# A change to a kernel

A Trainium2 kernel in raw Bass. Each change is traced through the code before it is run; then its result is given, and at the end why.

## The inputs

From the reference program:

~~~python
D_MODEL = 1024
BATCH = 1
SEQ = 256
DEPTH = 1
DEC_BATCH = 8
DEC_SEQ = 1
PAST_LEN = 1024
PAGE_SIZE = 128
HEAD_DIM = 64
NSA_HEADS = 8
NSA_GROUPS = 2
NSA_HPG = NSA_HEADS // NSA_GROUPS
CMP_BLK = 32
CMP_STRIDE = 16
SEL_BLK = 64
N_SEL = 16
WINDOW = 512
MOBA_HEADS = 8
MOBA_BLK = 256
MOBA_TOPK = 3
N_BUCKETS = 32
MAX_DISTANCE = 1024
PEER_HEADS = 8
PEER_N_KEYS = 128
PEER_HALF = 128
PEER_TOPK = 16
N_EXPERTS = PEER_N_KEYS * PEER_N_KEYS
NSA_QB = 64
MOBA_QB = 16
PEER_BLK = 256
DN_ALPHA = (2 * DEPTH) ** 0.25
DN_BETA = (8 * DEPTH) ** -0.25
LN_EPS = 1e-5
NEG = -1e30
SPLIT_SIZES = (NSA_HEADS * HEAD_DIM, 4 * NSA_GROUPS * HEAD_DIM, 2 * NSA_GROUPS * HEAD_DIM,
               3 * NSA_HEADS, MOBA_HEADS * HEAD_DIM, 2 * MOBA_HEADS * HEAD_DIM, 2 * D_MODEL)
N_IN = sum(SPLIT_SIZES)
kernel_name = 'hybrid_nsa_moba_peer_step'
_drawn_inputs = setup_inputs
def setup_inputs(seed: int = 0) -> dict:
    key = jax.random.key(seed)
    ks = jax.random.split(key, 24)
    f32 = jnp.float32
    n_pages = PAST_LEN // PAGE_SIZE
    n_pool = (DEC_BATCH * n_pages * 5) // 4
    win_len = min(WINDOW, PAST_LEN)
    def nrm(k, shape, scale):
        return jax.random.normal(k, shape, f32) * scale
    page_table = jax.random.permutation(ks[5], n_pool)[:DEC_BATCH * n_pages].reshape(DEC_BATCH, n_pages).astype(jnp.int32)
    return {
        'x_prompt': nrm(ks[0], (BATCH, SEQ, D_MODEL), 1.0),
        'x_sample': nrm(ks[1], (DEC_BATCH, DEC_SEQ, D_MODEL), 1.0),
        'cache_nsa': nrm(ks[2], (DEPTH, n_pool, PAGE_SIZE, 4, NSA_GROUPS, HEAD_DIM), 1.0),
        'cache_moba': nrm(ks[3], (DEPTH, n_pool, PAGE_SIZE, 2, MOBA_HEADS, HEAD_DIM), 1.0),
        'state_nsa_win': nrm(ks[4], (DEPTH, DEC_BATCH, win_len, 2, NSA_GROUPS, HEAD_DIM), 1.0),
        'page_table': page_table,
        'w_in': nrm(ks[6], (DEPTH, D_MODEL, N_IN), D_MODEL ** -0.5),
        'nsa_cmp_pe': nrm(ks[7], (DEPTH, 2, CMP_BLK, HEAD_DIM), 0.02),
        'nsa_cmp_w': nrm(ks[8], (DEPTH, 2, CMP_BLK, HEAD_DIM, HEAD_DIM), (CMP_BLK * HEAD_DIM) ** -0.5),
        'w_branch_a': nrm(ks[9], (DEPTH, NSA_HEADS * HEAD_DIM, D_MODEL), (NSA_HEADS * HEAD_DIM) ** -0.5),
        'w_branch_b': nrm(ks[10], (DEPTH, MOBA_HEADS * HEAD_DIM, D_MODEL), (MOBA_HEADS * HEAD_DIM) ** -0.5),
        'w_out': nrm(ks[11], (DEPTH, D_MODEL, D_MODEL), DN_BETA * D_MODEL ** -0.5),
        'ln1_g': 1.0 + nrm(ks[12], (DEPTH, D_MODEL), 0.02),
        'ln1_b': nrm(ks[13], (DEPTH, D_MODEL), 0.02),
        'peer_wq': nrm(ks[14], (DEPTH, D_MODEL, PEER_HEADS * 2 * PEER_HALF), D_MODEL ** -0.5),
        'peer_keys': nrm(ks[15], (DEPTH, PEER_HEADS, 2, PEER_N_KEYS, PEER_HALF), PEER_HALF ** -0.5),
        'peer_u': nrm(ks[16], (DEPTH, N_EXPERTS, D_MODEL), D_MODEL ** -0.5),
        'peer_v': nrm(ks[17], (DEPTH, N_EXPERTS, D_MODEL), DN_BETA),
        'ln2_g': 1.0 + nrm(ks[18], (DEPTH, D_MODEL), 0.02),
        'ln2_b': nrm(ks[19], (DEPTH, D_MODEL), 0.02),
        'rel_bias': nrm(ks[20], (N_BUCKETS, NSA_HEADS + MOBA_HEADS), 0.5),
    }
def setup_inputs(seed=0):
    import zlib
    import numpy as np
    out = dict(_drawn_inputs(seed))
    spreads = {}
    factors = {'nsa_cmp_pe': 3.829, 'ln2_g': 2.91, 'ln2_b': 2.842}
    for name, (base, spread) in spreads.items():
        noise = np.random.default_rng([zlib.crc32(name.encode()), seed]).standard_normal(out[name].shape)
        drawn = base * np.exp(spread * noise) if base else spread * noise
        out[name] = jnp.asarray(drawn.astype(out[name].dtype))
    for name, factor in factors.items():
        out[name] = (out[name] * factor).astype(out[name].dtype)
    return out
~~~

## The kernel

This version passes the check below. Parts that the changes do not touch are left out, as marked.

~~~python
import math
from contextlib import ExitStack
import concourse.bass as bass
from concourse import mybir
F32 = mybir.dt.float32
U32 = mybir.dt.uint32
I32 = mybir.dt.int32
ALU = mybir.AluOpType
ACT = mybir.ActivationFunctionType
AXX = mybir.AxisListType.X
P = 128
D = 1024
KD = D // P
TP = 256
NB = 8
T = TP + NB
HD = 64
NPAIR = 4
PAST = 1024
PAGE = 128
NPG = PAST // PAGE
NCMP_P = TP // 16 - 1
NCMP_D = PAST // 16 - 1
NEG = -1e30
SCALE = HD ** -0.5
ALPHA = 2.0 ** 0.25
EPS = 1e-5
ROWS = NB * 8
TOPK = 16
NH = 8
T_QA, T_QB, T_KC, T_VC, T_KS, T_VS, T_KW, T_VW, T_KB, T_VB, T_GATE, T_MRG = 0, 4, 8, 9, 10, 11, 12, 13, 14, 18, 22, 23
NT_IN = T_MRG + 16
KV0 = T_KC
NKV = T_GATE - T_KC
W_CONV = T_MRG
W_MRG = W_CONV + 2
W_BRANCH = W_MRG + 16
W_OUT = W_BRANCH + 8
W_Q = W_OUT + 8
NW = W_Q + 16
RING = 8
PGRING = 3
PGW = 640
STRIP = 32
STRIPS = P // STRIP
UNROLL = 2
GROUPS = 8
HEAD_T = 2
SLOTS = 8
TURN_G = SLOTS // UNROLL
TURN0 = (0, P // 8, P // 4)
TURNS = P // 4 + 1
FIRST_AT = {2: 4, 3: 5, 8: 6, 10: 7, 19: 8, 20: 9, 22: 10, 25: 11, 28: 12, 30: 13, 33: 14, 36: 15}
OTHERS_AT = {16: 0, 17: 1, 18: 2, 21: 3, 24: 4, 26: 5, 29: 6, 32: 7, 35: 8, 37: 9, 38: 10, 40: 11, 41: 12, 42: 13, 44: 14, 45: 15}
ITEM_HEADS = 6
BRANCH_BANK = (4, 6, 2, 4, 6, 2, 0, 4)
C_ID = 0
C_ONE = C_ID + P
C_MASKC = C_ONE + P
C_HM = C_MASKC + 2
C_GSUM = C_HM + 8
C_SELB = C_GSUM + ROWS
C_IDX = C_SELB + 8
C_DIAG = C_IDX + 16
C_MM = C_DIAG + 8
C_MN = C_MM + 512
C_JS = C_MN + P
C_ZJ = C_JS
C_ZE = C_ZJ + 60
C_M24 = C_ZE + 15
C_B24 = C_M24 + 8
C_KRED = C_B24 + 3
C_HMM = C_KRED + 8
C_SELM = C_HMM + 8
NCONST = C_SELM + 8
def ring_slots():
    slots, before, loads, last, count = [], [], [], {}, {}
    for n in range(NW):
        if W_OUT <= n < W_Q:
# ... lines 80 to 82 left out
            continue
        slot = n % RING if n < W_MRG else (n - W_MRG) % PGRING if n < W_BRANCH else (n - W_BRANCH + PGRING) % RING
        if n >= W_BRANCH and n - W_BRANCH < RING and slot >= PGRING:
            last[slot] = None
        slots.append(slot)
# ... lines 88 to 92 left out
W_SLOT, W_BEFORE, W_LOADS = ring_slots()
def found(tt, h):
    if tt == 0:
        return h + 1
    return NH + 1 if isinstance(h, int) and h == 0 else h + (NH + 2)
FOUND_S = NH + 2
ROWS_S = NB * NH
class Chain:
    def __init__(self, eng, sem):
        self.eng, self.sem, self.base, self.off = eng, sem, 0, 0
    def __call__(self, ins):
        self.off += 1
        ins.then_inc(self.sem, 1)
        self.eng.wait_ge(self.sem, self.base + self.off)
    def loose(self, ins):
        self.off += 1
        ins.then_inc(self.sem, 1)
    def settle(self):
        self.eng.wait_ge(self.sem, self.base + self.off)
    def enter(self, i, per, first=0):
        self.start, self.per = self.base + self.off, per
        self.base, self.off = i * per + (self.start - first * per), 0
    def leave(self, turns):
        assert self.off == self.per, (self.off, self.per)
        self.base, self.off = 0, self.start + turns * self.per
def hybrid_layer(nc, a):
    ctx = ExitStack()
    with ctx:
        def sb(name, shape, dt=F32):
            return ctx.enter_context(nc.sbuf_tensor(name, shape, dt))
        def sem(name):
            return ctx.enter_context(nc.semaphore(name))
        cst = sb("cst", [P, NCONST])
        x_n = sb("x_n", [P, 3, D])
        xT_r = sb("xT_r", [P, KD * T])
        feat_r = sb("feat_r", [P, NT_IN * T])
        kv_n = sb("kv_n", [P, 2, NKV, P])
        ring = sb("ring", [P, RING, D])
        big = sb("big", [P, 16384])
        pg_r = sb("pg_r", [P, NPG * PGW])
        ps = ctx.enter_context(nc.psum_tensor("ps", [P, 8, 512], F32))
# ... lines 134 to 139 left out
        feat = feat_r[:, :].rearrange("p (n t) -> p n t", t=T)
        xT = xT_r[:, :].rearrange("p (k t) -> p k t", t=T)
        ct = big[:, :].rearrange("p (a c g i n) -> p a c g i n", c=2, g=2, n=8, i=8)
        bias_p = pg_r[:, 0:4096].rearrange("p (h k) -> p h k", h=16)
        pages = ring[:, PGRING:RING, :].rearrange("p a b -> p (a b)").rearrange("p (g c) -> p g c", g=NPG)
        pages2 = pg_r[:, :].rearrange("p (g c) -> p g c", g=NPG)
        vpages = (pages, pages2)
        xT2_flat = feat_r[:, T_KC * T:(T_KC + KD) * T]
        xT2 = xT2_flat.rearrange("p (k t) -> p k t", t=T)
        o_n = big[:, 0:2048].rearrange("p (t h d) -> p t h d", t=2, h=16)
        qz = big[:, 2048:3072].rearrange("p (m r t) -> p m r t", m=2, r=2)
# ... lines 151 to 167 left out
        mT = feat_r[:, 8 * T:16 * T].rearrange("p (k t) -> p k t", t=T)
        oT = feat_r[:, 0:KD * T].rearrange("p (k t) -> p k t", t=T)
        kc_dk = sb("kc_dk", [P, NB * NCMP_D])
        bc_keep = sb("bc_keep", [P, 240])
# ... lines 172 to 180 left out
        dev1 = sb("dev1", [P, 2, 3])
        lnT = sb("lnT", [P, 2, KD])
        vc_dT = xT_r[:, 0:NB * NCMP_D]
        kcx = feat_r[:, T_MRG * T:T_MRG * T + 576].rearrange("p (c g k) -> p c g k", c=2, g=2)
        other = x_flat[:, NKV * P:NKV * P + 2 * NB * NCMP_D].rearrange("p (c b n) -> p c b n", c=2, b=NB)
        other_p = x_flat[:, 2816:2850].rearrange("p (c n) -> p c n", c=2)
        qbd_m = xT_r[:, 0:NB * P].rearrange("p (b j r) -> p b j r", b=NB, j=NPAIR)
        qa_r = sb("qa_r", [P, NB * ROWS])
        qbd_a = qa_r[:, :].rearrange("p (b r) -> p b r", b=NB)
# ... lines 190 to 195 left out
        h_rep = feat_r[:, 8192:9216]
        early = xT[:, :, P:2 * P]
        kv_flat = kv_n[:, :, :, :].rearrange("p t n c -> p (t n c)")
        diag = kv_flat[:, 0:2048].rearrange("p (g s k) -> p g s k", g=GROUPS, s=UNROLL)
# ... lines 200 to 217 left out
        alpha_id = qa_r[:, 0:P]
        ln_rows = pg_r[:, 0:4096].rearrange("p (n d) -> p n d", n=4)
        gk = sb("gk", [P, 3, P])
        eidx = sb("eidx", [P, 3, P], U32)
        idx_r = sb("idx_r", [P, 2, SLOTS], U32)
        dots = sb("dots", [P, GROUPS, UNROLL])
        gel = sb("gel", [P, GROUPS, UNROLL])
        wts = sb("wts", [P, GROUPS, UNROLL])
        gk_s = sb("gk_s", [P, 8])
        eidx_s = sb("eidx_s", [P, 8], U32)
        uv_rows = big[:, :].rearrange("p (s c) -> p s c", s=SLOTS)
        h_scr = nc.dram_tensor("h_scr", (NB, D), F32).ap()
        g_scr = nc.dram_tensor("g_scr", (NB, P), F32).ap()
        e_scr = nc.dram_tensor("e_scr", (NB, P), U32).ap()
        s_scr = nc.dram_tensor("s_scr", (NB, NH * 256), F32).ap()
        cst_in, pt_in, xT_in, x_in = (sem(n) for n in ("cst_in", "pt_in", "xT_in", "x_in"))
        pe_in = sem("pe_in")
        w_in = [sem(f"w_in{i}") for i in range(RING)]
        w_used = sem("w_used")
        bias_in, biasd_in = sem("bias_in"), sem("biasd_in")
        proj_sb, gates_sb = sem("proj_sb"), sem("gates_sb")
        kvt_mm, kvt_v, kvt_a = sem("kvt_mm"), sem("kvt_v"), sem("kvt_a")
        ct_in, cta_in, kcx_sb, comp_sb, vct_mm, vct_sb = (
            sem(n) for n in ("ct_in", "cta_in", "kcx_sb", "comp_sb", "vct_mm", "vct_sb"))
        qza_sb, qzb_sb, qk_mm, s_sb_, mx_sb, exp_sb, tp_mm, pt_v, pt_a, pv_mm, o_sb = (
            sem(n) for n in ("qza_sb", "qzb_sb", "qk_mm", "s_sb", "mx_sb", "exp_sb", "tp_mm", "pt_v", "pt_a", "pv_mm", "o_sb"))
        qz_zero = sem("qz_zero")
        oT_mm, oT_v = sem("oT_mm"), sem("oT_v")
        winpg_in = sem("winpg_in")
        kv_in = [sem("kv_in0"), sem("kv_in1")]
        kv_used = [sem("kv_used0"), sem("kv_used1")]
        vp_in = [[sem(f"vp_in{s}{q}") for q in range(4)] for s in range(2)]
        vp_used = [sem(f"vp_used{q}") for q in range(4)]
# ... lines 251 to 269 left out
        MRG_AHEAD = 4
        MRG_BANK = [(3, 4, 3)[i] if i < 3 else i % 2 for i in range(16)]
        EXP_AFTER = (0, 0, 1, 1)
        MRG_BEHIND = [(4,), (5, 6), (7,), (8, 9), (10,), (11, 12), (13,), (14, 15)]
# ... lines 274 to 280 left out
        def kind_of(s):
            return ("cmp", "sel", "win", "moba")[s]
        def load_segment(eng, g, landed):
            page = eng.value_load(ptab[0:1, bass.ds(g, 1)], min_val=0, max_val=79)
            eng.dma_start(big[:, :].rearrange("p (g k) -> p g k", k=2 * PAGE)[:, bass.ds(g, 1), :],
                          a["pack_cmp"][bass.ds(page, 1), :, :].rearrange("a p k -> p a k")).then_inc(landed, 16)
        def load_values(eng, places, b):
            if b == 0:
                for half in range(2):
                    eng.wait_ge(kv_used[half], NB)
            if b == 1:
                eng.wait_ge(kev_sb, 2)
            for q in places:
                if b >= 2:
                    eng.wait_ge(vp_used[q], b - 1)
                for g in range(2):
                    page = eng.value_load(ptab[0:1, b * NPG + 2 * q + g:b * NPG + 2 * q + g + 1], min_val=0, max_val=79)
                    eng.dma_start(vpages[b % 2][:, 2 * q + g:2 * q + g + 1, :],
                                  a["pack_kv"][1, bass.ds(page, 1), :, :].rearrange("a p c -> p a c")).then_inc(vp_in[b % 2][q], 16)
        @block.sync
        def _(sp):
            sp.dma_start(xT_r[:, :], a["xT"]).then_inc(xT_in, 16)
            def weight(n):
                if W_BEFORE[n] is not None:
                    sp.wait_ge(w_used, W_BEFORE[n] + 1)
                sp.dma_start(ring[:, W_SLOT[n], :], a["wall"][n]).then_inc(w_in[W_SLOT[n]], 16)
            for n in range(RING):
                weight(n)
            sp.dma_start(cst[:, :], a["consts"]).then_inc(cst_in, 16)
            turns = W_MRG // RING
            with sp.Fori(1, turns) as it:
                for j in range(RING):
                    sp.wait_ge(w_used, it * RING + (j + 1 - RING))
                    sp.dma_start(ring[:, j:j + 1, :], a["wall"][bass.ds(it * RING + j, 1), :, :].rearrange("a p c -> p a c")
                                 ).then_inc(w_in[j], 16)
            for n in range(turns * RING, W_MRG):
                weight(n)
            sp.wait_ge(pt_in, 16)
            sp.wait_ge(w_used, W_CONV)
            def load_chunk(which, b, first_page, buf, uses):
                if uses is not None:
                    sp.wait_ge(kv_used[buf], uses)
                for g in range(4):
                    page = sp.value_load(ptab[0:1, bass.ds(b * NPG + (first_page + g), 1)], min_val=0, max_val=79)
                    sp.dma_start(pages[:, buf * 4 + g:buf * 4 + g + 1, :],
                                 a["pack_kv"][which, bass.ds(page, 1), :, :].rearrange("a p c -> p a c")).then_inc(kv_in[buf], 16)
            for half in range(2):
                if half == 0:
                    load_chunk(0, 0, 0, 0, None)
                    sp.dma_start(a["win_sample"][:, 0:511, :], a["win_state"][:, 1:512, :]).then_inc(out_w, 16)
                    sp.wait_ge(w_used, W_MRG)
                    load_chunk(0, 1, 0, 1, None)
                    for n in range(W_MRG, W_MRG + PGRING):
                        weight(n)
                with sp.Fori(1 - half, NB // 2) as i:
                    for r in range(2):
                        load_chunk(0, i * 2 + r, 4 * half, r, i + NB // 2 * half)
            sp.wait_ge(s_sb_, 4 * NPAIR - 1)
            sp.dma_start(xT2_flat, a["xT"]).then_inc(xT_in, 16)
            load_values(sp, (0, 2), 0)
            load_values(sp, (0, 2), 1)
            for n in range(W_MRG + PGRING, W_MRG + MRG_AHEAD + PGRING):
                weight(n)
            for b in range(2, NB):
                load_values(sp, (0, 2), b)
                for i in MRG_BEHIND[b - 2]:
                    if W_MRG + i + PGRING < W_BRANCH:
                        weight(W_MRG + i + PGRING)
            def load_out(c):
                sp.dma_start(w_out[c], a["wall"][W_OUT + 4 * c:W_OUT + 4 * c + 4].rearrange("n p k -> p n k")).then_inc(wo_in[c], 16)
            sp.wait_ge(od_mm, NB - 1)
            for n in range(W_BRANCH, W_OUT):
                weight(n)
            sp.wait_ge(win_mm, 1)
# ... lines 355 to 357 left out
            sp.wait_ge(out_kv, 16 * 9)
            sp.dma_start(x_n[:, 0:2, :], a["x_prompt"].rearrange("(t p) d -> p t d", p=P)).then_inc(x_in, 16)
            sp.dma_start(x_n[0:NB, 2, :], a["x_sample"]).then_inc(x_in, 16)
            sp.dma_start(lnT[:, :, :], a["ln1_T"]).then_inc(lnT_in, 16)
            for c in range(2):
# ... lines 363 to 381 left out
            sp.wait_ge(es_out, 16)
            with nc.allow_non_contiguous_dma(reason="a small re-layout"):
                for h in range(NH):
                    sp.dma_start(gk_s[:, h:h + 1], g_scr.rearrange("n (h k) -> n k h", h=NH)[:, :, h:h + 1]).then_inc(gks_in, 16)
# ... lines 386 to 396 left out
        def _(pool):
            own = Chain(pool, pool_own)
            pool.dma_start(ptab[:, :], a["page_table"]).then_inc(pt_in, 16)
            pool.dma_start(kcx[:, :, :, TP // 2:], a["peT"]).then_inc(pe_in, 16)
            pool.wait_ge(pt_in, 16)
            with pool.Fori(0, NB * NPG - 2 * (T_MRG // 2)) as g:
                load_segment(pool, g, ct_in)
            pool.dma_start(bias_p, a["bias_p"].rearrange("p (h k) -> p h k", h=16)).then_inc(bias_in, 16)
# ... lines 405 to 410 left out
            def stage_q(j, first):
                for m, tile in ((0, T_QA), (1, T_QB)):
                    done = (qza_sb, qzb_sb)[m]
                    if not first:
                        pool.wait_ge(qk_mm, j * 4 + (m - 1))
                    for r in range(2):
                        pool.tensor_copy(qz[r * HD:(r + 1) * HD, m:m + 1, r, :],
                                         feat[r * HD:(r + 1) * HD, bass.ds(j + tile, 1), 0:TP]).then_inc(done, 1)
# ... lines 419 to 422 left out
            pool.wait_ge(qzb_sb, 2)
            own(pool.memset(xT_r[:, :], 0.0))
            own(pool.memset(qa_r[:, :], 0.0))
            qm = xT_r[:, 0:NB * P]
            for r in range(2):
                rows = slice(r * HD, (r + 1) * HD)
# ... lines 429 to 434 left out
            pool.engine_nop().then_inc(qbd_sb, 1)
            with pool.Fori(1, NPAIR) as j:
                stage_q(j, False)
            for b in range(NB):
                load_values(pool, (1, 3), b)
            def fetch_turn(turn, half, idx_ap):
                zero = isinstance(turn, int) and turn == 0
                pool.tensor_copy(idx_r[:, half, :], idx_ap).then_inc(idx_st, 1)
                pool.wait_ge(idx_st, turn + 1)
                pool.sem_inc(idx_go, 1)
                for g in range(TURN_G):
                    if not zero:
                        pool.wait_ge(v_used, turn * SLOTS + (UNROLL * (g + 1) - SLOTS))
                        pool.sem_inc(idx_go, 1)
                    for s in range(UNROLL):
                        slot = g * UNROLL + s
                        if zero and slot in (4, 6):
                            pool.wait_ge(w_used, W_OUT + 4 * (slot // 2 - 1))
                        off = bass.IndirectOffsetOnAxis(ap=idx_r[:, half, slot:slot + 1], axis=0)
                        pool.indirect_dma_start(uv_rows[:, slot, :], None, a["peer_uv"], off).then_inc(uv_in[slot], 16)
            def rows_of_head(tt, h):
                pool.wait_ge(e_sb, found(tt, h))
                pool.sem_inc(idx_go, 1)
                for i in range(HEAD_T):
                    fetch_turn(h * HEAD_T + (TURN0[tt] + i), i, eidx[:, tt, bass.ds(h * TOPK + i * SLOTS, SLOTS)])
            for tt in range(2):
                rows_of_head(tt, 0)
                with pool.Fori(1, NH) as h:
                    rows_of_head(tt, h)
            pool.wait_ge(eis_in, 16 * NH)
            fetch_turn(TURN0[2], 0, eidx_s[:, :])
        @block.scalar
        def _(act):
            act.sem_inc(proj_sb, 2)
            act.wait_ge(pt_in, 16)
            with act.Fori(0, T_MRG // 2) as i:
                for j in range(2):
                    load_segment(act, i * 2 + (NB * NPG - 2 * (T_MRG // 2) + j), cta_in)
                    act.wait_ge(w_used, i * 2 + (j + 1))
                    nc.scalar.copy(feat[:, bass.ds(i * 2 + j, 1), :], ps[:, j:j + 1, 0:T]).then_inc(proj_sb, 1)
            act.wait_ge(w_used, T_MRG)
            nc.scalar.copy(feat[:, T_GATE, :], ps[:, 0, 0:T]).then_inc(proj_sb, 1)
            act.wait_ge(proj_sb, T_MRG + 2)
            for c in range(2):
                for g in range(2):
                    for r in range(2):
                        nc.scalar.copy(kcx[r * HD:(r + 1) * HD, c, g, 0:TP // 2],
                                       feat[g * HD:(g + 1) * HD, T_KC + c, r:TP:2]).then_inc(kcx_sb, 1)
            nc.scalar.activation(feat[:, T_GATE, :], feat[:, T_GATE, :], ACT.Sigmoid).then_inc(gates_sb, 1)
# ... lines 484 to 521 left out
            def turn(u, s):
                act.wait_ge(tp_mm, u + 1)
                n = 384 if s else 256
                rows = P if s else NCMP_P
                nc.scalar.copy(pT[0:rows, 0:n], ps[0:rows, 2, 0:n]).then_inc(pt_a, 1)
            def body(j, last):
                for s in range(4):
                    turn(j * 4 + s, s)
                    if not (last and s == 3):
                        exps(j * 4 + (s + 1), (s + 1) % 4)
            exps(0, 0)
            with act.Fori(0, NPAIR - 1) as j:
                body(j, False)
            body(NPAIR - 1, True)
            def merge_copy(i):
                n = W_MRG + i
                act.wait_ge(w_used, n + 1)
                if i < MRG_AHEAD:
                    nc.scalar.copy(feat[:, T_MRG + i, :], ps[:, MRG_BANK[i], 0:T]).then_inc(proj_sb, 1)
                else:
                    nc.scalar.activation(feat[:, T_MRG + i, :], ps[:, MRG_BANK[i], 0:T], ACT.Sigmoid).then_inc(proj_sb, 1)
# ... lines 543 to 557 left out
            def deviation(n):
                tt = n
                r = P if tt < 2 else NB
                act.wait_ge(var_sb, n + 3)
                nc.scalar.sqrt(stats[0:r, 15:16], stats[0:r, 14:15]).then_inc(std_sb, 1)
            def features(tt):
                act.wait_ge(hT_mm, tt + 1)
                r = P if tt < 2 else NB
                for k in range(KD if tt else KD // 2):
                    nc.scalar.activation(xT[:, k, tt * P:tt * P + r], ps[:, (0, 6, 0)[tt] + k // 4, (k % 4) * P:(k % 4) * P + r], ACT.Identity,
                                         bias=lnT[:, 1, k:k + 1], scale=lnT[:, 0, k:k + 1]).then_inc(hT_sb, 1)
            act.wait_ge(var_sb, 1)
# ... lines 570 to 572 left out
            def first_features(n):
                act.wait_ge(q0_mm, n + 1)
                if n >= 2:
                    act.wait_ge(sc0_mm, n - 1)
                nc.scalar.copy(qT2[:, n % 2, 0:P], ps[:, n % 2, 0:P]).then_inc(q0_sb, 1)
            def first_scores(n):
                act.wait_ge(sc0_mm, n + 1)
                at = rest[:, n, :] if n < 2 else early[:, n, :] if n < 8 else scores[:, n * P:(n + 1) * P]
                nc.scalar.copy(at, ps[:, 2 + n % 2, 0:P]).then_inc(sc0_sb, 1)
            def other_features(n):
                act.wait_ge(w_used, W_Q + n + 1)
                if n >= 2:
                    act.wait_ge(sc_mm, n - 1)
                nc.scalar.copy(qT2[:, n % 2, P:T], ps[:, n % 2, P:T]).then_inc(q_sb, 1)
            def other_scores(n):
                act.wait_ge(sc_mm, n + 1)
                nc.scalar.copy(scores[:, 2048 + n * P:2048 + (n + 1) * P], ps[:, 2 + n % 2, P:2 * P]).then_inc(sc_sb, 1)
                nc.scalar.copy(scores_s[0:NB, n * P:(n + 1) * P], ps[0:NB, 2 + n % 2, 2 * P:3 * P]).then_inc(sc_sb, 1)
            def expert_exps(count, c):
                r = (P, ROWS_S)[c]
                act.wait_ge(fsub_sb, count)
                nc.scalar.activation(bexp[0:r, c, :], best[0:r, c, :], ACT.Exp, bias=nbest[0:r, c:c + 1],
                                     accum_out=gsum[0:r, c:c + 1]).then_inc(gexp_sb, 1)
            def weights(g, q, weight_of, sample=False):
                act.wait_ge(dot_sb, g * UNROLL + UNROLL)
                nc.scalar.activation(gel[:, q, :], dots[:, q, :], ACT.Gelu).then_inc(gel_sb, 1)
                if not (isinstance(g, int) and g < GROUPS):
                    act.wait_ge(v_used, g * UNROLL + (UNROLL - GROUPS * UNROLL))
                act.wait_ge(gel_sb, g + 1)
                for s in range(UNROLL):
                    own.loose(nc.scalar.activation(wts[:, q, s:s + 1], weight_of(s), ACT.Copy, scale=gel[:, q, s:s + 1]))
                own.settle()
                for s in range(UNROLL):
                    out, src = (diag[:, q, s, 0:NB], cst[:, C_KRED:C_KRED + NB]) if sample else (diag[:, q, s, :], ident)
                    nc.scalar.activation(out, src, ACT.Copy, scale=wts[:, q, s:s + 1]).then_inc(diag_sb, 1)
            def head_group(tt, h, q):
                last = isinstance(h, int) and h == NH - 1
                if q == 4 and not (last and tt == 1):
                    expert_exps(NH + 1 if last else h + (NH + 3) if tt else found(0, h + 1), 0)
                if q == 6 and last and tt == 0:
                    expert_exps(FOUND_S, 1)
                if q == 0:
                    act.wait_ge(nm_sb, found(tt, h))
                weights(h * GROUPS + (TURN_G * TURN0[tt] + q), q,
                        lambda s: gk[:, tt, bass.ds(h * TOPK + (q * UNROLL + s), 1)])
            def heads(tt, lo, hi):
                with act.Fori(lo, hi) as h:
                    own.enter(h, GROUPS * UNROLL, lo)
                    for q in range(GROUPS):
                        head_group(tt, h, q)
                own.leave(hi - lo)
# ... lines 624 to 632 left out
            def mix_features(n):
                act.wait_ge(w_used, W_OUT + n + 1)
                if n >= 2:
                    act.wait_ge(mixt_mm, n - 1)
                nc.scalar.copy(mixT[:, n % 2, :], ps[:, n % 2, P:T]).then_inc(mixt_sb, 1)
# ... lines 638 to 662 left out
                head_group(0, 7, q)
            for q in range(GROUPS):
                head_group(1, 0, q)
            deviation(0)
            heads(1, 1, 7)
            for q in range(GROUPS):
                head_group(1, 7, q)
            act.wait_ge(gks_in, 16 * NH)
            for q in range(TURN_G):
                weights(TURN_G * TURN0[2] + q, q, lambda s: gk_s[:, q * UNROLL + s:q * UNROLL + s + 1], sample=True)
            deviation(1)
            deviation(2)
        @block.tensor
        def _(pe):
            mm, tp = nc.tensor.matmul, nc.tensor.transpose
            pe.wait_ge(xT_in, 16)
            def proj_body(it, tiles):
                for j in range(tiles):
                    pe.wait_ge(w_in[j], it * 16 + 16)
                    pe.wait_ge(proj_sb, it * RING + (j + 1))
                    for k in range(KD):
                        last = mm(ps[:, j % 2, 0:T], ring[:, j, k * P:(k + 1) * P], xT[:, k, :], start=(k == 0), stop=(k == KD - 1))
                    last.then_inc(w_used, 1)
            full = T_MRG // RING
            with pe.Fori(0, full) as it:
                proj_body(it, RING)
            proj_body(full, T_MRG - full * RING)
            pe.wait_ge(proj_sb, T_MRG + 2)
            pe.wait_ge(cst_in, 16)
            for g in range(12):
                if g >= 2:
                    pe.wait_ge(kvt_v if g % 2 == 0 else kvt_a, g // 2)
                n = 4 if g % 4 < 3 else 2
                for i in range(n):
                    t = KV0 + (g % 4) * 4 + i
                    if g < 8:
                        last = tp(ps[:, 2 + g % 2, i * P:(i + 1) * P], feat[:, t, (g // 4) * P:(g // 4 + 1) * P], ident)
                    else:
                        last = tp(ps[0:NB, 2 + g % 2, i * P:(i + 1) * P], feat[:, t, TP:T], ident)
                last.then_inc(kvt_mm, 1)
# ... lines 703 to 710 left out
            for c in range(2):
                n = W_CONV + c
                pe.wait_ge(w_in[W_SLOT[n]], 16 * W_LOADS[n])
                if c:
                    pe.wait_ge(kvt_v, 6)
                for i in range(8):
                    w = ring[:, W_SLOT[n], i * P:(i + 1) * P]
                    for g in range(2):
                        mm(ps[:, 4 + 2 * c + g, :].rearrange("p (a n) -> p a n", n=8), w, ct[:, :, c, g, i, :], start=(i == 0), stop=(i == 7))
# ... lines 720 to 729 left out
            def keys(s, j):
                if s == 0:
                    return kc_p[:, 0, 0:NCMP_P]
                return feat[:, {1: T_KS, 2: T_KW, 3: T_KB + j}[s], 0:TP]
# ... lines 734 to 819 left out
                mm(ps[at:at + STRIP, 4, 0:NCMP_D], qbd_a[:, b, at:at + STRIP], kc_dk[:, b * NCMP_D:(b + 1) * NCMP_D], start=b % 4 == 0, stop=b % 4 == 3,
                   tile_position=(0, at))
            pe.wait_ge(ez_sb, 1)
            mm(ps[:, 4, 64:65], ez[:, 2 * ROWS:], cst[:, C_ONE:C_ONE + 1], start=True, stop=True)
            for i in (1, 2):
                mm(ps[0:ROWS, 4, 64 + i:65 + i], ez[:, (i - 1) * ROWS:i * ROWS], cst[:, C_ONE:C_ONE + 1], start=True, stop=True)
            mm(ps[0:ROWS, 4, 72:75], gz[:, :], cst[0:24, C_B24:C_B24 + 3], start=True, stop=True).then_inc(sd_mm, 1)
            pe.wait_ge(winpg_in, 32)
            for b, at in halves:
                last = mm(ps[at:at + STRIP, 6, :], qbd_a[:, b, at:at + STRIP], win_k[:, b, :], start=b % 4 == 0, stop=b % 4 == 3, tile_position=(0, at))
            last.then_inc(win_mm, 1)
            def merge_gate(i):
                n = W_MRG + i
                pe.wait_ge(w_in[W_SLOT[n]], 16 * W_LOADS[n])
                if i == 0:
                    pe.wait_ge(xT_in, 32)
                if i >= 2:
                    pe.wait_ge(proj_sb, T_MRG + 2 + (i - 1))
                for k in range(KD):
                    last = mm(ps[:, MRG_BANK[i], 0:T], ring[:, W_SLOT[n], k * P:(k + 1) * P], xT2[:, k, :], start=(k == 0), stop=(k == KD - 1))
                last.then_inc(w_used, 1)
            pe.wait_ge(oT_v, 1)
            pe.wait_ge(imp_rd, 1)
            mm(ps[0:ROWS, 2, 0:NCMP_D], cst[0:ROWS, C_GSUM:C_GSUM + ROWS], pc, start=True, stop=True).then_inc(imp_mm, 1)
            merge_gate(0)
            pe.wait_ge(dmax_sb, 1)
            merge_gate(1)
            merge_gate(2)
            pe.wait_ge(pd_sb, 1)
            for g in range(NPG):
                tp(ps[:, 7 * (g // 4), (g % 4) * P:(g % 4 + 1) * P], pm[:, g * P:(g + 1) * P], ident)
# ... lines 851 to 860 left out
            def add_own(b):
                pe.wait_ge(od_sb, b + 1)
                mm(ps[0:4 * NB, 2, 0:P], cst[:, C_ZJ + 28 - 4 * b:C_ZJ + 60 - 4 * b], sel_n[:, b % 2, :], start=b == 0, stop=b == NB - 1)
                mm(ps[0:NB, 3, :], cst[:, C_ZE + 7 - b:C_ZE + 15 - b], sel_m[:, b % 2, :], start=b == 0, stop=b == NB - 1).then_inc(oc_mm, 1)
                if b == 0:
                    for at, t in ((0, T_VS), (2, T_VW)):
                        for g in range(2):
                            mm(ps[0:4 * NB, 2, g * HD:(g + 1) * HD], pnz[:, at + g, :], smp_n[:, t - KV0, g * HD:(g + 1) * HD], start=False, stop=False)
                    mm(ps[0:NB, 3, :], ident[0:NB, 0:NB], new_m, start=False, stop=False)
# ... lines 870 to 900 left out
            def branch(n, cols, bank, done):
                w = W_BRANCH + n
                for m in range(2):
                    for k in range(4):
                        last = mm(ps[:, bank + m, cols], ring[:, W_SLOT[w], (m * 4 + k) * P:(m * 4 + k + 1) * P], oT[:, m * 4 + k, cols],
                                  start=(k == 0), stop=(k == 3))
                last.then_inc(done, 1)
            first, others = slice(0, P), slice(P, T)
            for n in range(8):
                w = W_BRANCH + n
                pe.wait_ge(w_in[W_SLOT[w]], 16 * W_LOADS[w])
                if n >= 2:
                    pe.wait_ge(m0_sb, n - 1)
# ... lines 914 to 920 left out
            for c in range(2):
                pe.wait_ge(wo_in[c], 16)
                for k in range(KD):
                    last = mm(ps[:, c, :], mT[:, k, first], w_out[c][:, :, k * P:(k + 1) * P], start=(k == 0), stop=(k == KD - 1))
                last.then_inc(out0_mm, 1)
            def rows_to_features(tt):
                r = P if tt < 2 else NB
                pe.wait_ge(nrm_sb, tt + 1)
                for half in range(2):
                    for i in range(4):
                        k = half * 4 + i
                        last = tp(ps[:, (0, 6, 0)[tt] + half, i * P:i * P + r], x_n[0:r, tt, k * P:(k + 1) * P], ident[0:r, 0:r])
                last.then_inc(hT_mm, 1)
            def features_times(n, cols, done):
                w = W_Q + n
                for k in range(KD):
                    last = mm(ps[:, n % 2, cols], ring[:, W_SLOT[w], k * P:(k + 1) * P], xT[:, k, cols], start=(k == 0), stop=(k == KD - 1))
                last.then_inc(done, 1)
            def keys_of(n):
                return keysT[n // 8][:, n % 8, :]
            def first_query(n):
                w = W_Q + n
                pe.wait_ge(w_in[W_SLOT[w]], 16 * W_LOADS[w])
                if n >= 2:
                    pe.wait_ge(q0_sb, n - 1)
                features_times(n, first, q0_mm)
            def first_keys(n):
                pe.wait_ge(q0_sb, n + 1)
                if n >= 2:
                    pe.wait_ge(sc0_sb, n - 1)
                mm(ps[:, 2 + n % 2, first], qT2[:, n % 2, first], keys_of(n), start=True, stop=True).then_inc(sc0_mm, 1)
            pe.wait_ge(oTd_sb, 1)
            def other_branch(n):
                if n in (3, 4, 7):
                    pe.wait_ge(m_sb, n - 2 if n < 7 else 4)
                branch(n, others, BRANCH_BANK[n], w_used)
# ... lines 957 to 959 left out
            other_branch(2)
            pe.wait_ge(hT_sb, KD)
            first_query(0)
            first_query(1)
# ... lines 964 to 980 left out
            def mix_rows(n):
                pe.wait_ge(mixt_sb, n + 1)
                if n >= 2:
                    pe.wait_ge(mix_sb, n - 1)
                for tt in (1, 2):
                    r = P if tt < 2 else NB
                    last = tp(ps[0:r, 2 + n % 2, tt * P:(tt + 1) * P], mixT[:, n % 2, (tt - 1) * P:(tt - 1) * P + r], ident)
                last.then_inc(mixt_mm, 1)
            for n in range(8):
                if n >= 2:
                    pe.wait_ge(mixt_sb, n - 1)
                for k in range(KD):
                    last = mm(ps[:, n % 2, others], w_out[n // 4][:, n % 4, k * P:(k + 1) * P], mT[:, k, others], start=(k == 0), stop=(k == KD - 1))
                last.then_inc(w_used, 1)
                if n:
                    mix_rows(n - 1)
            def other_query(n):
                w = W_Q + n
                pe.wait_ge(w_in[W_SLOT[w]], 16 * W_LOADS[w])
                if n == 0:
                    pe.wait_ge(hT_sb, 3 * KD)
                if n >= 2:
                    pe.wait_ge(q_sb, n - 1)
                features_times(n, others, w_used)
            def other_keys(n):
                pe.wait_ge(q_sb, n + 1)
                if n >= 2:
                    pe.wait_ge(sc_sb, 2 * (n - 1))
                for tt in (1, 2):
                    r = P if tt < 2 else NB
                    last = mm(ps[0:r, 2 + n % 2, tt * P:(tt + 1) * P], qT2[:, n % 2, tt * P:tt * P + r], keys_of(n), start=True, stop=True)
                last.then_inc(sc_mm, 1)
            def residual(tt):
                for c in range(2):
                    if tt < 2:
                        mm(ps[:, 4 + 2 * tt + c, :], alpha_id, x_n[:, tt, c * 512:(c + 1) * 512], start=True, stop=False)
                    else:
                        mm(ps[0:NB, c, :], alpha_id[0:NB, 0:NB], x_n[0:NB, 2, c * 512:(c + 1) * 512], start=True, stop=False)
            def add_rows(tt, h, q):
                for s in range(UNROLL):
                    slot = (q % TURN_G) * UNROLL + s
                    pe.wait_ge(diag_sb, h * TOPK + (SLOTS * TURN0[tt] + q * UNROLL + s + 1))
                    stop = isinstance(h, int) and s == UNROLL - 1 and (tt == 2 and q == TURN_G - 1 or h == 7 and q == GROUPS - 1)
                    for c in range(2):
                        row = uv_rows[:, slot, D + c * 512:D + (c + 1) * 512]
                        if tt < 2:
                            last = mm(ps[:, 4 + 2 * tt + c, :], diag[:, q, s, :], row, start=False, stop=stop)
                        else:
                            last = mm(ps[0:NB, c, :], diag[:, q, s, 0:NB], row, start=False, stop=stop)
                    last.then_inc(v_used, 1)
# ... lines 1031 to 1059 left out
            for tt, lo in ((0, ITEM_HEADS), (1, 0)):
                with pe.Fori(lo, 7) as h:
                    for q in range(GROUPS):
                        add_rows(tt, h, q)
# ... lines 1064 to 1068 left out
        def _(dve):
            own = Chain(dve, dve_own)
            v = nc.vector
            TT, TS, STT = v.tensor_tensor, v.tensor_scalar, v.scalar_tensor_tensor
# ... lines 1073 to 1088 left out
                def put(i):
                    return ez[rows, (i - 1) * ROWS:i * ROWS].rearrange("p (b h) -> p h b", h=8)
# ... lines 1091 to 1199 left out
            R = ROWS
# ... lines 1201 to 1209 left out
            def drop_one(rows, score, n, mask, tmp):
                own(v.tensor_reduce(small[0:rows, 44:45], score, AXX, ALU.min))
                own(TS(tmp, score, small[0:rows, 44:45], None, ALU.is_equal))
                own(TT(tmp, tmp, cst[0:rows, C_IDX + 1:C_IDX + 1 + n], ALU.mult))
                own(v.tensor_reduce(small[0:rows, 45:46], tmp, AXX, ALU.max))
                own(TS(mask, cst[0:rows, C_IDX + 1:C_IDX + 1 + n], small[0:rows, 45:46], NEG, ALU.is_equal, ALU.mult))
# ... lines 1216 to 1277 left out
            def own_columns(b):
                dve.wait_ge(od_mm, b + 1)
                if b >= 2:
                    dve.wait_ge(oc_mm, b - 1)
                own(TT(sel_n[:, b % 2, :], ps[:, 5 + 2 * (b % 2), 0:P], cst[:, C_MN:C_MN + P], ALU.mult))
                TT(sel_m[:, b % 2, :], ps[:, 4 + 2 * (b % 2), :], cst[:, C_MM:C_MM + 512], ALU.mult).then_inc(od_sb, 1)
# ... lines 1284 to 1295 left out
            def gate_sum(n, cols, bank, done):
                own.loose(TT(mT[:, n, cols], ps[:, bank, cols], feat[:, T_MRG + n, cols], ALU.mult))
                own.loose(TT(mtmp[:, cols], ps[:, bank + 1, cols], feat[:, T_MRG + 8 + n, cols], ALU.mult))
                own.settle()
                own(TT(mT[:, n, cols], mT[:, n, cols], mtmp[:, cols], ALU.add))
                dve.sem_inc(done, 1)
# ... lines 1302 to 1309 left out
            def gate_sum_others(lo, hi):
                for n in range(lo, hi):
                    dve.wait_ge(w_used, W_BRANCH + n + 1)
                    gate_sum(n, others, BRANCH_BANK[n], m_sb)
            own(v.memset(mean_var[:, :, :], 1.0))
            dve.wait_ge(x_in, 32)
            for c in range(2):
                half = slice(c * 512, (c + 1) * 512)
# ... lines 1318 to 1329 left out
            dve.wait_ge(hT_mm, 1)
            for k in range(KD // 2, KD):
                TS(xT[:, k, 0:P], ps[:, 1, (k % 4) * P:(k % 4 + 1) * P], lnT[:, 0, k:k + 1], lnT[:, 1, k:k + 1], ALU.mult, ALU.add).then_inc(hT_sb, 1)
            gate_sum_others(2, 3)
            def mix_others(lo, hi):
                for n in range(lo, hi):
                    dve.wait_ge(mixt_mm, n + 1)
                    cols = slice(n * P, (n + 1) * P)
                    own.loose(STT(x_n[:, 1, cols], x_n[:, 1, cols], ALPHA, ps[:, 2 + n % 2, P:2 * P], ALU.mult, ALU.add))
                    own.loose(STT(x_n[0:NB, 2, cols], x_n[0:NB, 2, cols], ALPHA, ps[0:NB, 2 + n % 2, 2 * P:3 * P], ALU.mult, ALU.add))
                    own.settle()
                    dve.sem_inc(mix_sb, 1)
            def row_stats(tt):
                r = P if tt < 2 else NB
                for half in range(2):
                    own.loose(v.bn_stats(stats1[0:r, tt, 6 * half:6 * half + 6], x_n[0:r, tt, half * 512:(half + 1) * 512]))
                own.settle()
            def other_variances():
                for tt in (1, 2):
                    r = P if tt < 2 else NB
                    own.loose(v.bn_aggr(mean_var[0:r, tt, :], stats1[0:r, tt, :].rearrange("p (a b) -> p a b", a=2)))
                own.settle()
                TS(dev1[:, 1, 1:3], mean_var[:, 1:3, 1], EPS, None, ALU.add).then_inc(var_sb, 1)
            def norm_rows(tt):
                if tt == 1:
                    dve.wait_ge(std_sb, 2)
                    own(v.reciprocal(dev1[:, 1, 1:3], dev1[:, 0, 1:3]))
                r = P if tt < 2 else NB
                TS(x_n[0:r, tt, :], x_n[0:r, tt, :], mean_var[0:r, tt, 0:1], dev1[0:r, 1, tt:tt + 1], ALU.subtract, ALU.mult).then_inc(nrm_sb, 1)
            def layer_rows(tt):
                r = P if tt < 2 else NB
                own(TT(x_n[0:r, tt, :], x_n[0:r, tt, :], ln_rows[0:r, 0, :], ALU.mult))
                own(TT(x_n[0:r, tt, :], x_n[0:r, tt, :], ln_rows[0:r, 1, :], ALU.add))
                dve.sem_inc(h_sb, 1)
# ... lines 1364 to 1379 left out
            def find(tt, h, part):
# ... lines 1381 to 1384 left out
                def largest(k):
                    carry()
                    for i in halves:
                        own.loose(v.max(val[0:r, i, k:k + 8], rest[0:r, i, :]))
                    own.settle()
                    carry()
                    for i in halves:
                        own.loose(v.max_index(idu[0:r, i, k:k + 8], val[0:r, i, k:k + 8], rest[0:r, i, :]))
                    own.settle()
                if part == 0:
                    if tt == 2:
                        own(v.tensor_copy(rest[0:r, :, :].rearrange("p c k -> p (c k)"), scores_s[0:r, 0:256]))
                    elif tt == 0 and isinstance(h, int) and 1 <= h < 4:
                        own(v.tensor_copy(rest[0:r, :, :], early[0:r, 2 * h:2 * h + 2, :]))
                    elif tt or not isinstance(h, int) or h:
                        own(v.tensor_copy(rest[0:r, :, :].rearrange("p c k -> p (c k)"), scores[0:r, bass.ds(h * 256 + tt * 2048, 256)]))
                    largest(0)
# ... lines 1402 to 1438 left out
            def normalise(tt, h, count):
                r, c = (P, 0) if tt < 2 else (ROWS_S, 1)
                dve.wait_ge(gexp_sb, count)
                own(v.reciprocal(gsum[0:r, c:c + 1], gsum[0:r, c:c + 1]))
                own(TS(gk[0:r, tt, bass.ds(h * TOPK, TOPK)], bexp[0:r, c, :], gsum[0:r, c:c + 1], None, ALU.mult))
                dve.sem_inc(nm_sb, 1)
            def dot(g, q, turn, hrow):
                if not (isinstance(g, int) and g < GROUPS):
                    dve.wait_ge(gel_sb, g + (1 - GROUPS))
                for s in range(UNROLL):
                    slot = (q % TURN_G) * UNROLL + s
                    dve.wait_ge(uv_in[slot], turn * 16 + 16)
                    v.tensor_tensor_reduce(out=uv_rows[:, slot, 0:D], in0=uv_rows[:, slot, 0:D], in1=hrow, scale=1.0, scalar=0.0,
                                           op0=ALU.mult, op1=ALU.add, accum_out=dots[:, q, s:s + 1]).then_inc(dot_sb, 1)
# ... lines 1453 to 1476 left out
            def steady(tt, h):
                head(tt, h, {0: [(tt, h + 1, 2)], 1: [(tt, h + 1, 3)], 6: [(tt, h + 2, 0)], 7: [(tt, h + 2, 1)]},
                     {6: [(tt, h + 1, h + (NH + 3) if tt else h + 2)]}, {} if tt else {6: h * 2 + 6})
            def heads(tt, lo, hi, per):
                with dve.Fori(lo, hi) as h:
                    own.enter(h, per, lo)
                    steady(tt, h)
                own.leave(hi - lo)
# ... lines 1485 to 1528 left out
            def tile_out(tt):
                dve.wait_ge(v_used, 8 * (TURN0[tt] + P // 8 if tt < 2 else TURNS))
                src = ps[0:NB, 0:2, :] if tt == 2 else ps[:, 4 + 2 * tt:6 + 2 * tt, :]
                layer_norm(tt, 2, y_sb, src.rearrange("p a b -> p (a b)"))
# ... lines 1533 to 1541 left out
OUT_SHAPES = {
# ... lines 1543 to 1545 left out
OUT_NAMES = list(OUT_SHAPES)
def bucket(np, n):
    n = np.asarray(n)
    nf = np.maximum(n, 1).astype(np.float32)
    large = 16 + (np.log(nf / np.float32(16)) / math.log(1024 / 16) * 16).astype(np.int32)
    return np.where(n < 16, n, np.minimum(large, 31))
# ... lines 1552 to 1578 left out
def kernel(**inputs):
# ... lines 1580 to 1590 left out
    def tiles(m):
        k, n = m.shape
        return m.reshape(k // P, P, n // P, P).transpose(2, 1, 0, 3).reshape(n // P, P, k)
# ... lines 1594 to 1597 left out
    wall = np.concatenate([tiles(w_feat)[:T_MRG], conv.reshape(2, P, D), tiles(w_feat)[T_MRG:], tiles(branch), tiles(i["w_out"][0]), tiles(i["peer_wq"][0])], axis=0)
# ... lines 1599 to 1614 left out
    strips = [np.concatenate([np.tile(rb[:, 8 + 2 * j:10 + 2 * j], (1, NB)), np.zeros((32, STRIP - 2 * NB), np.float32)], axis=1) for j in range(NPAIR)]
    tab_dec = np.concatenate([np.tile(rb[:, 0:8], (1, NB)), *strips], axis=1)
# ... lines 1617 to 1636 left out
    for name, v in arrays.items():
        v = np.ascontiguousarray(v)
        feeds[name] = v
        aps[name] = nc.dram_tensor(name, v.shape, mybir.dt.from_np(v.dtype), kind="ExternalInput").ap()
    for name, shape in OUT_SHAPES.items():
        aps[name] = nc.dram_tensor(name, shape, F32, kind="ExternalOutput").ap()
# ... lines 1643 to 1651 left out
~~~

## The check

Each version is built for the chip and then run in the instruction-level simulator with its race detector on. The run must end, and the outputs must be finite and agree with the reference within bounds. A version can fail by a data race, a semaphore race, a deadlock, NaN or inf, wrong values, a read of memory that it has not written, or a refusal by the build. The simulator fills memory that was never written with NaN and refuses most reads of bytes that still belong to an earlier tile. The race detector takes semaphore waits and drains, with what follows from them, as order. Queue order serves between TensorE's matmuls and transposes, except in the row-tile case below; on another engine it does not order a compute instruction's write after an earlier compute instruction's read, whatever the distance. It also counts as data races, when nothing orders them, two engines on one PSUM bank and 32-partition quadrant, reads included; two matmuls from different row tiles of one tiling mode into one bank and quadrant; and two Pool instructions in which different Q7 cores both read or both write the same 16 partitions, the cores being counted from each operand's start partition. A wait on an engine's compute instruction covers its earlier compute instructions. Most reads of SBUF or PSUM bytes last written under another tensor's name are refused, padding included.

## Change 1, to the kernel above

~~~diff
--- before.py
+++ after.py
@@ -232,6 +232,7 @@
         s_scr = nc.dram_tensor("s_scr", (NB, NH * 256), F32).ap()
         cst_in, pt_in, xT_in, x_in = (sem(n) for n in ("cst_in", "pt_in", "xT_in", "x_in"))
         pe_in = sem("pe_in")
+        w0_in, xT2_in = sem("w0_in"), sem("xT2_in")
         w_in = [sem(f"w_in{i}") for i in range(RING)]
         w_used = sem("w_used")
         bias_in, biasd_in = sem("bias_in"), sem("biasd_in")
@@ -299,12 +300,13 @@
                                   a["pack_kv"][1, bass.ds(page, 1), :, :].rearrange("a p c -> p a c")).then_inc(vp_in[b % 2][q], 16)
         @block.sync
         def _(sp):
-            sp.dma_start(xT_r[:, :], a["xT"]).then_inc(xT_in, 16)
             def weight(n):
                 if W_BEFORE[n] is not None:
                     sp.wait_ge(w_used, W_BEFORE[n] + 1)
                 sp.dma_start(ring[:, W_SLOT[n], :], a["wall"][n]).then_inc(w_in[W_SLOT[n]], 16)
-            for n in range(RING):
+            sp.dma_start(ring[:, 0, 0:D // 2], a["wall"][0][:, 0:D // 2]).then_inc(w0_in, 16)
+            sp.dma_start(ring[:, 0, D // 2:], a["wall"][0][:, D // 2:]).then_inc(w_in[0], 16)
+            for n in range(1, RING):
                 weight(n)
             sp.dma_start(cst[:, :], a["consts"]).then_inc(cst_in, 16)
             turns = W_MRG // RING
@@ -336,7 +338,7 @@
                     for r in range(2):
                         load_chunk(0, i * 2 + r, 4 * half, r, i + NB // 2 * half)
             sp.wait_ge(s_sb_, 4 * NPAIR - 1)
-            sp.dma_start(xT2_flat, a["xT"]).then_inc(xT_in, 16)
+            sp.dma_start(xT2_flat, a["xT"]).then_inc(xT2_in, 16)
             load_values(sp, (0, 2), 0)
             load_values(sp, (0, 2), 1)
             for n in range(W_MRG + PGRING, W_MRG + MRG_AHEAD + PGRING):
@@ -465,6 +467,8 @@
             fetch_turn(TURN0[2], 0, eidx_s[:, :])
         @block.scalar
         def _(act):
+            for k in range(0, KD, 2):
+                act.dma_start(xT[:, k:k + 2, :], a["xT"].rearrange("p (k t) -> p k t", t=T)[:, k:k + 2, :]).then_inc(xT_in, 16)
             act.sem_inc(proj_sb, 2)
             act.wait_ge(pt_in, 16)
             with act.Fori(0, T_MRG // 2) as i:
@@ -675,16 +679,24 @@
         @block.tensor
         def _(pe):
             mm, tp = nc.tensor.matmul, nc.tensor.transpose
-            pe.wait_ge(xT_in, 16)
             def proj_body(it, tiles):
                 for j in range(tiles):
-                    pe.wait_ge(w_in[j], it * 16 + 16)
+                    initial = isinstance(it, int) and it == 0 and j == 0
+                    if initial:
+                        pe.wait_ge(w0_in, 16)
+                    else:
+                        pe.wait_ge(w_in[j], it * 16 + 16)
                     pe.wait_ge(proj_sb, it * RING + (j + 1))
                     for k in range(KD):
+                        if initial and k % 2 == 0:
+                            pe.wait_ge(xT_in, 8 * k + 16)
+                        if initial and k == KD // 2:
+                            pe.wait_ge(w_in[0], 16)
                         last = mm(ps[:, j % 2, 0:T], ring[:, j, k * P:(k + 1) * P], xT[:, k, :], start=(k == 0), stop=(k == KD - 1))
                     last.then_inc(w_used, 1)
             full = T_MRG // RING
-            with pe.Fori(0, full) as it:
+            proj_body(0, RING)
+            with pe.Fori(1, full) as it:
                 proj_body(it, RING)
             proj_body(full, T_MRG - full * RING)
             pe.wait_ge(proj_sb, T_MRG + 2)
@@ -832,7 +844,7 @@
                 n = W_MRG + i
                 pe.wait_ge(w_in[W_SLOT[n]], 16 * W_LOADS[n])
                 if i == 0:
-                    pe.wait_ge(xT_in, 32)
+                    pe.wait_ge(xT2_in, 16)
                 if i >= 2:
                     pe.wait_ge(proj_sb, T_MRG + 2 + (i - 1))
                 for k in range(KD):
~~~

### Trace

1. The diff, hunk by hunk.
 - Semaphores `w0_in` and `xT2_in` are added.
 - SP no longer loads `xT_r`. Weight tile 0 into ring slot 0 becomes two half loads: columns 0..511 raise `w0_in`, columns 512..1023 raise `w_in[0]`. The loop starts at tile 1.
 - The later load of `xT2_flat` raises `xT2_in` in place of `xT_in`.
 - The scalar queue gains four loads of `xT[:, k:k + 2, :]`, k = 0, 2, 4, 6, each raising `xT_in` by 16.
 - TensorE loses its `xT_in` wait of 16. `proj_body` gets an `initial` case that waits on `w0_in`, `xT_in` and `w_in[0]` among the eight matmuls. Trip 0 is unrolled out of the `Fori`.
 - `merge_gate(0)` waits `xT2_in` 16 in place of `xT_in` 32.

2. Shapes and bytes of the new loads. T = 264 and KD = 8, so `xT_r` holds 2112 floats per partition. `xT[:, k:k + 2, :]` covers 528 contiguous floats starting at 264k, and the source is `a["xT"]` viewed the same way. The four pieces cover 0..527, 528..1055, 1056..1583 and 1584..2111, with no gap or overlap. The loads are plain fp32 copies from DRAM to SBUF on the ACT queue, which is a legal HWDGE issuer. In the weight split, `a["wall"][0]` is [128, 1024], and both halves match `ring[:, 0, 0:512]` and `ring[:, 0, 512:]`. No new SBUF is taken.

3. Does the weight split leave a matmul reading bytes not yet landed? Matmul k reads ring columns 128k..128k+127. For k = 0..3 these are columns 0..511, covered by `pe.wait_ge(w0_in, 16)`. At k = 4 = `KD // 2` the line `pe.wait_ge(w_in[0], 16)` runs first, which covers 512..1023. Each of these semaphores has one DMA in flight at that point, so 16 means that DMA in full. The next load into slot 0 is tile 8, which waits `w_used` ≥ 8 + (0 + 1 − 8) = 1. That comes only after matmul k = 7 of tile 0, behind both weight waits. `w_in[0]` still rises by 16 per tile, so the trip `it = 1` wait of 32 keeps its meaning. This place is sound.

4. The loop split. `T_MRG` is 23 and `full` is 2. Before, `Fori(0, 2)` ran trips 0 and 1, then `proj_body(2, 7)`. Now `proj_body(0, 8)` is followed by `Fori(1, 2)` with one trip, then `proj_body(2, 7)`: tiles 0..7, 8..15 and 16..22. Inside the `Fori`, `it` is 1 and not 0, so `initial` is false; for it = 2 it is likewise false by value. The `proj_sb` waits are 1..8, then 9..16, then 17..23. ACT starts the semaphore at 2 and adds one per copy, so tile 2 in bank 0 needs 3, the copy of tile 0. The bank rotation is unchanged.

5. The scalar queue. The four loads come before `act.sem_inc(proj_sb, 2)` and wait on nothing, so the start of the projection cannot block on a cycle. TensorE's first wait is `w0_in`, raised by SP's first instruction, which has no wait before it. Nothing here hangs.

6. The `xT2` hunk. `xT2_in` has one printed DMA and one printed wait, both with 16. The printed `merge_gate(0)` wait needs exactly that load. Whether an omitted line also waits for `xT_in` cannot be told; the shown uses agree with each other.

7. Now the `xT_in` waits in the initial tile. The producer is
 `act.dma_start(xT[:, k:k + 2, :], ...).then_inc(xT_in, 16)` for k = 0, 2, 4, 6,
 and no wait stands between the four, so all four can be in flight together. The consumer is `pe.wait_ge(xT_in, 8 * k + 16)`, giving 16 at k = 0, 32 at k = 2, 48 at k = 4 and 64 at k = 6. Can 16 be reached before the first piece has landed? The Trainium skill's DMA page says that a DMA's 16 is made of separate increments from the engines it uses, that they finish independently, and that completion is not FIFO per issuing engine. These pieces span 128 partitions, so each uses k = 16 engines. Suppose engine 5 is late while engines 0..4 and 6..15 have finished piece 0: the count is 15. One of those engines then finishes its share of piece 1: the count is 16. Engine 5's partitions of piece 0 are still in flight, yet the wait of 16 passes. The same page names this hazard: two DMAs in flight sharing one semaphore, with a wait on an intermediate multiple met by the later DMA's early completions.

8. Does some other line restore the order? The `w0_in` wait covers a load from SP's queue, which says nothing about ACT's loads. `proj_sb` ≥ 1 is met by `act.sem_inc(proj_sb, 2)`, which follows the issue of the four DMAs but not their completion. No per-piece semaphore exists and ACT never waits between pieces. So at k = 0 the matmul on `xT[:, 0, :]` is guarded only by a count of 16 out of a possible 64. The waits at 32 and 48 have the same weakness; only 64 at k = 6 equals the total and is sound.

9. Contrast with other printed counts. `x_in` has two DMAs and its visible wait is 32, the total; `gks_in` is waited at 16 * NH, the total of its eight loads. In the projection each weight slot has its own `w_in` semaphore, with reuse gated by `w_used`. Those waits name full totals or single loads, while the new ones at 16, 32 and 48 do not.

10. Later readers of `xT` in tiles 1..22 follow the wait of 64 on the TensorE queue, so all pieces are in by then. Pool's `memset(xT_r)` comes after `qzb_sb` and therefore after the projections. No further hazard appears.

11. Weighing. The halves of the weight tile, the unrolled trip and `xT2_in` hold. The fault is in `xT_in`: waits at 16, 32 and 48 can be met by different sets of increments from four unordered DMAs. The first such wait is met at the first matmul. The unordered read of `xT` is the consequence, but the ambiguous wait comes before it and exists on the program as written, so a semaphore race is the expected first report, ahead of a data race on the same bytes. Finite values might even come out right on a friendly timing, which does not remove the ambiguity.

Verdict before the run: it fails with a semaphore race (chance of passing: 8 in 100).

### Result

The version failed with a semaphore race.

~~~text
SemaphoreRace: PE (I-3868) waits for semaphore $102 xT_in >= 16, which can be met by Activation (I-2343) (incremented it to 16) and also by Activation (I-2346) (incremented it to 64): on hardware the wait may pass after either.
~~~

## Trying a fix

Step 7 found this: Activation I-2343 and I-2346 are the first and last `xT` piece loads, counting `xT_in` to 16 and 64, and PE I-3868 is the k = 0 wait. Each piece needs its own semaphore, waited at 16, which also mends the waits of 32 and 48.

~~~diff
--- before.py
+++ after.py
@@ -231,5 +231,6 @@
         e_scr = nc.dram_tensor("e_scr", (NB, P), U32).ap()
         s_scr = nc.dram_tensor("s_scr", (NB, NH * 256), F32).ap()
-        cst_in, pt_in, xT_in, x_in = (sem(n) for n in ("cst_in", "pt_in", "xT_in", "x_in"))
+        cst_in, pt_in, x_in = (sem(n) for n in ("cst_in", "pt_in", "x_in"))
+        xT_in = [sem(f"xT_in{i}") for i in range(KD // 2)]
         pe_in = sem("pe_in")
         w0_in, xT2_in = sem("w0_in"), sem("xT2_in")
@@ -469,5 +470,5 @@
         def _(act):
             for k in range(0, KD, 2):
-                act.dma_start(xT[:, k:k + 2, :], a["xT"].rearrange("p (k t) -> p k t", t=T)[:, k:k + 2, :]).then_inc(xT_in, 16)
+                act.dma_start(xT[:, k:k + 2, :], a["xT"].rearrange("p (k t) -> p k t", t=T)[:, k:k + 2, :]).then_inc(xT_in[k // 2], 16)
             act.sem_inc(proj_sb, 2)
             act.wait_ge(pt_in, 16)
@@ -690,5 +691,5 @@
                     for k in range(KD):
                         if initial and k % 2 == 0:
-                            pe.wait_ge(xT_in, 8 * k + 16)
+                            pe.wait_ge(xT_in[k // 2], 16)
                         if initial and k == KD // 2:
                             pe.wait_ge(w_in[0], 16)
~~~

Each `xT_in[k // 2]` has one load and one wait of 16, so only that piece can meet it, and the two matmuls behind the wait read only that piece. Four semaphores replace one, three more in all. The semaphore total and any left-out use of `xT_in` are the open risks; the weight halves, the unrolled trip and `xT2_in` look sound. A pass is likely. Chance of passing: 90 in 100.

The patched version passed the check.

The pass confirms that one semaphore per piece ends the race and that three more semaphores fit; the patched version was not run on a chip. The patch cures the fault: each wait of 16 now names one load in full. It adds no order between the four loads and gives up no part of the change. The forecast left open a left-out use of `xT_in`. The weight halves, the unrolled trip and `xT2_in` passed together; no run tested one alone.

## Why change 1 failed

The rule comes from the Trainium skill's DMA page: the engines post their increments independently, so with two DMAs in flight on one semaphore a wait for the earlier one's count can pass before that one has landed. A chip would be harmed: the first matmuls could read stale partitions of `xT`. Before the change one load raised `xT_in` to 16, and the second, behind `s_sb_`, was waited at the total, 32.

The trace in hindsight. Step 7 decided it, and step 8 closed the possible rescues, since `w0_in` and `proj_sb` order nothing about the landings.

Step 6 left open whether an omitted line waits for `xT_in`. The patched version makes that name a list and still builds, which speaks against any left-out wait on it as a single semaphore. Its pass, with the weight halves, the unrolled trip and `xT2_in` kept, agrees with steps 3, 4 and 6 in the simulator.

To carry over. When several DMAs that can be in flight together raise one semaphore, as when one load is split into pieces issued back to back, check whether the consumer waits at a partial total; a partial total does not show that a given load has landed, while their full total, or one semaphore per load, does.
